# A change to a kernel

A Trainium2 kernel in raw Bass. Each change is traced through the code before it is run; then its result is given, and at the end why.

## The inputs

From the reference program:

~~~python
D_MODEL = 1024
BATCH = 1
SEQ = 256
DEPTH = 2
D_FF = 2816
N_EVEN = (DEPTH + 1) // 2
N_ODD = DEPTH // 2
N_ADA = 9
EPS = 1e-6
NEG_INF = -1e30
Q_BLOCK = 128
CONV_WIDTH = 512
CONV_GROUPS = 8
CONV_TAPS = 3
MLA_HEADS = 8
MLA_NOPE = 64
MLA_ROPE = 32
MLA_V = 64
Q_LORA = 256
KV_LORA = 128
ROPE_THETA = 10000.0
HY_IN = 3 * CONV_WIDTH + Q_LORA + KV_LORA + MLA_ROPE
HY_MIX = CONV_WIDTH + MLA_HEADS * MLA_V
NSA_HEADS = 16
NSA_KV_HEADS = 2
NSA_GROUP = NSA_HEADS // NSA_KV_HEADS
NSA_DK = 64
CMP_BLOCK = 32
CMP_STRIDE = 16
CMP_HID = 128
SLC_BLOCK = 64
N_SEL = 8
WINDOW = 512
FORCE_SCORE = 1e4
NSA_KV_W = 2 * NSA_KV_HEADS * NSA_DK
NSA_IN = NSA_HEADS * NSA_DK + 3 * NSA_KV_W + 3 * NSA_HEADS
N_MIXERS = 2
CONV_WIDTH_2 = 31
N_HEADS = 8
HEAD_DIM = 64
QK_WIDTH = N_HEADS * 2 * HEAD_DIM
V_WIDTH = N_HEADS * 2 * HEAD_DIM
RMS_EPS = 1e-6
SUBLN_EPS = 1e-5
LN_EPS = 1e-5
N_CONV_LAYERS = (DEPTH + 1) // 2
N_ATTN_LAYERS = DEPTH // 2
_drawn_inputs = setup_inputs
def setup_inputs(seed=0):
    out = dict(first_inputs(seed))
    for name, value in second_inputs(seed + 1).items():
        if name != "x":
            out[name + "_2"] = value
    return out
def setup_inputs(seed=0):
    import zlib
    import numpy as np
    out = dict(_drawn_inputs(seed))
    spreads = {}
    factors = {'norm_g': 3.615,
     'hy_q_norm': 8.0,
     'hy_kv_norm': 8.0,
     'nsa_cmp_pe': 21.264,
     'nsa_gate_b': 23.262,
     'attn_lambda_q1_2': 6.694,
     'attn_lambda_q2_2': 3.944,
     'conv_b_pw1_2': 2.667,
     'conv_ln_b_2': 2.809}
    for name, (base, spread) in spreads.items():
        noise = np.random.default_rng([zlib.crc32(name.encode()), seed]).standard_normal(out[name].shape)
        drawn = base * np.exp(spread * noise) if base else spread * noise
        out[name] = __import__('jax').numpy.asarray(drawn.astype(out[name].dtype))
    for name, factor in factors.items():
        out[name] = (out[name] * factor).astype(out[name].dtype)
    return out
~~~

## The kernel

This version passes the check below. Parts that the changes do not touch are left out, as marked.

~~~python
import math
from contextlib import ExitStack
from itertools import groupby
import numpy as np
import concourse.bass as bass
from concourse import mybir
F32 = mybir.dt.float32
F32R = mybir.dt.float32r
BF16 = mybir.dt.bfloat16
I32 = mybir.dt.int32
ALU = mybir.AluOpType
ACT = mybir.ActivationFunctionType
AXX = mybir.AxisListType.X
P = 128
T = 256
TT = T // P
D = 1024
KD = D // P
# ... lines 19 to 21 left out
SLAB = 2048
EPS = 1e-6
# ... lines 24 to 31 left out
def inv_freq():
    half = 16
# ... lines 34 to 36 left out
    at = 0
# ... lines 38 to 66 left out
    def take(self, name, n=1):
        v = self.get(name, 0)
        self[name] = v + n
        return v
def program(nc, x_in, pos_in, vec_in, con_in, ada_in, stream_in, out):
    ctx = ExitStack()
    with ctx:
        def sb(name, shape, dt=F32):
            return ctx.enter_context(nc.sbuf_tensor(name, shape, dt))
        def ps(name, shape):
            return ctx.enter_context(nc.psum_tensor(name, shape, F32))
        def sem(name):
            return ctx.enter_context(nc.semaphore(name))
        raw = [sb(f"raw{s}", [P, SLAB]) for s in range(3)]
        hi = [sb(f"hi{s}", [P, SLAB], F32R) for s in range(3)]
        lo = [sb(f"lo{s}", [P, SLAB], F32R) for s in range(3)]
# ... lines 83 to 85 left out
        hf = sb("hf", [P, KD, T])
        h_hi = sb("h_hi", [P, KD, T], F32R)
        h_lo = sb("h_lo", [P, KD, T], F32R)
        silu = sb("silu", [P, 2 * T])
        gf = sb("gf", [P, 2 * T])
        g_hi = sb("g_hi", [P, 2 * T], F32R)
        g_lo = sb("g_lo", [P, 2 * T], F32R)
        z_hi = sb("z_hi", [P, 2 * T], F32R)
        z_lo = sb("z_lo", [P, 2 * T], F32R)
# ... lines 95 to 100 stand in the diff
        mod = sb("mod", [P, 2 * NADA * KD])
        gain = sb("gain", [P, KD])
        gate = sb("gate", [P, KD])
        gate_bias = sb("gate_bias", [P, KD])
        eps_ = sb("eps", [P, 2])
        ln_eps = sb("ln_eps", [P, 1])
        ident = sb("ident", [P, P])
# ... lines 108 to 121 left out
        kT = sb("kT", [P, KD, T])
# ... lines 123 to 133 left out
        Y = ps("Y", [P, KD, T])
        AB = ps("AB", [P, 2, 512])
        M = ps("M", [P, 512])
        N = ps("N", [P, 512])
# ... lines 138 to 143 left out
        lo_done = [sem(f"lo_done{s}") for s in range(3)]
        used = [sem(f"used{s}") for s in range(3)]
# ... lines 146 to 155 left out
        x_new = sem("x_new")
        sq_ready = sem("sq_ready")
        pair_ready = sem("pair_ready")
        y_ready = sem("y_ready")
        stat_ready = sem("stat_ready")
# ... lines 161 to 167 stand in the diff
        silu_done = sem("silu_done")
        gf_done = sem("gf_done")
        ghi_done = sem("ghi_done")
        glo_done = sem("glo_done")
# ... lines 172 to 191 left out
        p_ready = sem("p_ready")
        t_ready = sem("t_ready")
        pt_ready = sem("pt_ready")
        pv_done = sem("pv_done")
# ... lines 196 to 202 stand in the diff
        maps_ready = sem("maps_ready")
        head_var = sem("head_var")
        head_root = sem("head_root")
        nsa_ot = sem("nsa_ot")
# ... lines 207 to 233 left out
        def mm3(out_, w_hi, w_lo, r_hi, r_lo, start, stop, **kw):
            nc.tensor.matmul(out_, w_hi, r_hi, start=start, stop=False, **kw)
            nc.tensor.matmul(out_, w_hi, r_lo, start=False, stop=False, **kw)
            return nc.tensor.matmul(out_, w_lo, r_hi, start=False, stop=stop, **kw)
        block = ctx.enter_context(nc.Block())
        plan = [("begin",)]
        for n in range(6):
            layer, j = divmod(n, 3)
            plan.append(("norm", n))
            plan.append([("ffn", 2 * layer + j // 2), ("hybrid",) if layer == 0 else ("nsa",)][j == 1])
            plan.append(("add", n))
        plan.append(("final",))
        for n in range(6):
            layer, j = divmod(n, 3)
            plan.append(("norm", 6 + n))
            plan.append([("ffn", 4 + 2 * layer + j // 2), ("conformer",) if layer == 0 else ("diff",)][j == 1])
            plan.append(("add", 6 + n))
        plan.append(("end",))
        NSLAB = sum({"ffn": 3 * NSTEP, "hybrid": 14, "nsa": 16, "conformer": 12, "diff": 16}.get(kind, 0)
# ... lines 253 to 270 stand in the diff
        BANKS = ((0, 1), (2, 3), (4, 5), (6, 7))
        def tail_first(kind, n=6):
            return n % 3 != 1 if kind == "add" else kind == "final" or 0 < n < 6 and n % 3 != 2
        def place(kind, n=6):
            ks = [k for part in (TAIL if tail_first(kind, n) else BANKS) for k in part]
            return {k: i for i, k in enumerate(ks)}
# ... lines 277 to 372 left out
        def pre_gain(n):
            l, j = divmod(n - 6, 3)
            return v("mix_pre", l * KD, KD) if j == 1 else v("ffn_pre", (2 * l + j // 2) * KD, KD)
# ... lines 376 to 381 stand in the diff
        ab_tok = by_token(AB[:, :, :])
        def tok(t_):
            return t_[:, :].rearrange("p (t n) -> p t n", t=TT)
        def result_bank(eng, c, n, b):
            last = c["slab"] - c["ahead"] - 1
            if n % 3 == 1:
                j = last - 3 + b
                eng.wait_ge(used[j % 3], j // 3 + 1)
            elif b < len(TAIL) - 1:
                eng.wait_ge(y_ready, 4 * (n // 3 * 2 + n % 3 // 2) + b + 1)
            else:
                eng.wait_ge(used[last % 3], last // 3 + 1)
        @block.sync
        def _(sp):
            c = Count()
            def load(slot, slab, n):
                if not isinstance(n, int) or n:
                    sp.wait_ge(lo_done[slot], n)
                sp.dma_start(raw[slot][:, :], stream_in[bass.ds(slab, 1), :, :].rearrange("a p n -> (a p) n")
                             ).then_inc(raw_in[slot], 16)
# ... lines 402 to 404 left out
            def load_unit(slot, first, part, n):
                if not isinstance(n, int) or n:
                    sp.wait_ge(lo_done[slot], n)
                sp.dma_start(raw[slot][:, :].rearrange("p (s n) -> p s n", s=2),
                             stream_in[bass.ds(first, 2), :, part * SLAB // 2:(part + 1) * SLAB // 2].rearrange(
                                 "s p n -> p s n")).then_inc(raw_in[slot], 16)
# ... lines 411 to 418 left out
            def begin():
# ... lines 420 to 425 left out
                sp.dma_start(hf[:, :, :].rearrange("p k t -> p (k t)")[:, 0:NCON], con_in).then_inc(con_loaded, 16)
# ... lines 427 to 429 left out
                for n in range(2):
                    half = slice(n * SLAB, (n + 1) * SLAB)
                    sp.dma_start(ada_raw[:, 0, half], ada_in[3, :, half]).then_inc(ada_late[n], 16)
# ... lines 433 to 473 left out
            def end():
                for k in range(0, KD, 2):
                    sp.wait_ge(x_new, c["x_new"] - KD + k + 2)
# ... lines 477 to 485 left out
        def _(pe):
            c = Count()
            def slab():
                j = c.take("slab")
                pe.wait_ge(lo_done[j % 3], j // 3 + 1)
# ... lines 491 to 496 left out
            def keep_warm(n):
                for _ in range(n):
                    nc.tensor.matmul(AB[:, 1, :], zero_b[:, 0:P], zero_b[:, :], start=True, stop=True)
            def begin():
# ... lines 501 to 526 left out
                for j in range(PAIR):
                    for k in range(KD // 2):
                        nc.tensor.matmul(first_bank(3)[:, j * WIDE:(j + 1) * WIDE], w[k][:, j * P:(j + 1) * P],
                                         cact[:, k:k + 1].to_broadcast([P, WIDE]), start=(j == 0 and k == 0), stop=False,
                                         skip_group_check=True)
                spread()
                pe.wait_ge(ada_part, KD // 2)
                for j in range(PAIR):
                    mm = nc.tensor.matmul(first_bank(3)[:, j * WIDE:(j + 1) * WIDE], ada_acc[:, j * P:(j + 1) * P],
                                          one[:, 0:1].to_broadcast([P, WIDE]), start=False, stop=True,
                                          skip_group_check=True)
                mm.then_inc(ada_first, 1)
            def sums(parts, ones_):
                for i, (done, n, sq) in enumerate(parts):
                    pe.wait_ge(done, n)
                    for t in range(TT):
                        mm = nc.tensor.matmul(M[:, t * WIDE:(t + 1) * WIDE], sq[:, t * P:(t + 1) * P], ones_[:, 0:WIDE],
                                              start=(i == 0 and t == 0), stop=(i == len(parts) - 1),
                                              skip_group_check=True)
# ... lines 546 to 560 left out
            def tree_sums(sq, kind, n=6):
                s0, p0, at = c.take("sq", KD), c.take("pair", 3), place(kind, n)
                parts = [(sq_ready, s0 + at[k] + 1, sq[:, k, :]) for k in (4, 5, 6, 7)]
# ... lines 564 to 567 left out
            def stat_tree(sq, kind, n=6):
                tree_sums(sq, kind, n)
                spread(fill=(4, 5))
            def norm(n):
# ... lines 572 to 577 stand in the diff
                        pe.wait_ge(ada_mod, ADA_MIX[1] + 1)
                    stat_tree(hf, "norm", n)
                c.take("h", KD)
            def wait_h(k):
                pe.wait_ge(h_ready, c["h"] - KD + k + 1)
            def unit(slot):
                return [w[slot][:, :].rearrange("p (s k n) -> p k s n", s=2, k=KD // 2) for w in (hi, lo)]
            def mm3_tok(out_, k, t, w_hi, w_lo, start, stop):
                at = slice(t * P, (t + 1) * P)
                nc.tensor.matmul(out_, h_hi[:, k, at], w_hi, start=start, stop=False)
                nc.tensor.matmul(out_, h_hi[:, k, at], w_lo, start=False, stop=False)
                return nc.tensor.matmul(out_, h_lo[:, k, at], w_hi, start=False, stop=stop)
            def up(slot, part):
                w_hi, w_lo = unit(slot)
# ... lines 592 to 595 left out
                mm.then_inc(used[slot], 1)
            def first_up():
                c.take("half")
                js = [c.take("slab") for _ in range(2)]
                for part, j in enumerate(js):
                    pe.wait_ge(lo_done[j % 3], j // 3 + 1)
                    w_hi, w_lo = unit(j % 3)
                    for kk in range(KD // 2):
                        k = part * KD // 2 + kk
                        if k:
                            wait_h(k)
                            for t in range(TT):
                                mm = mm3_tok(y_tok[:, t], k, t, w_hi[:, kk], w_lo[:, kk], False, k == KD - 1)
                            continue
                        pe.wait_ge(hh_ready, c["h"] - KD + 1)
                        for t in range(TT):
                            for w in (w_hi, w_lo):
                                nc.tensor.matmul(y_tok[:, t], h_hi[:, 0, t * P:(t + 1) * P], w[:, 0], start=w is w_hi,
                                                 stop=False)
                        wait_h(0)
                        for t in range(TT):
                            nc.tensor.matmul(y_tok[:, t], h_lo[:, 0, t * P:(t + 1) * P], w_hi[:, 0], start=False,
                                             stop=False)
                    mm.then_inc(used[j % 3], 1)
# ... lines 620 to 626 left out
            def by_chunk(banks):
                js = [c.take("slab") for _ in banks]
                half = c.take("half") + 1
                pe.wait_ge(hh_ready, c["h"] - KD + 1)
                for i, (j, bank) in enumerate(zip(js, banks)):
                    s_ = j % 3
                    pe.wait_ge(*((lo_half, half) if i else (lo_done[s_], j // 3 + 1)))
# ... lines 634 to 638 left out
                for j, bank in zip(js, banks):
                    for cc in range(2):
                        nc.tensor.matmul(bank[:, cc * T:(cc + 1) * T], hi[j % 3][:, cc * P:(cc + 1) * P], h_lo[:, 0, :],
                                         start=False, stop=False, skip_group_check=True)
                for k in range(1, KD):
                    wait_h(k)
                    for i, (j, bank) in enumerate(zip(js, banks)):
                        s_ = j % 3
                        if i == 1 and k == KD // 2:
                            pe.wait_ge(lo_done[s_], j // 3 + 1)
                        for cc in range(2):
                            at = k * 2 * P + cc * P
                            mm = mm3(bank[:, cc * T:(cc + 1) * T], hi[s_][:, at:at + P], lo[s_][:, at:at + P],
                                     h_hi[:, k, :], h_lo[:, k, :], False, k == KD - 1,
# ... lines 653 to 668 stand in the diff
                                 t_hi[:, cc * T:(cc + 1) * T], t_lo[:, cc * T:(cc + 1) * T],
                                 first and n % 2 == 0 and cc == 0, False, skip_group_check=True)
# ... lines 671 to 680 stand in the diff
                ring = step_slots(c.take("slab", 3 * NSTEP - 3))
                def step(i, ada, first=False, last=False):
                    pe.wait_ge(lo_done[ring[0][0]], i + (ring[0][1] + 1))
                    up(ring[0][0], 0)
                    if first:
                        turn_gated(i + g0)
                    pe.wait_ge(lo_done[ring[1][0]], i + (ring[1][1] + 1))
                    up(ring[1][0], 1)
                    pe.wait_ge(lo_done[ring[2][0]], i + (ring[2][1] + 1))
# ... lines 690 to 694 left out
                    down(ring[2][0], first=first, between=behind if last else None)
                    if not last:
                        behind()
                step(1, n_ada > 0, first=True)
# ... lines 699 to 701 left out
                        step(i, ada)
                step(NSTEP - 1, NSTEP - 1 <= n_ada, last=True)
                j = c.take("slab")
                pe.wait_ge(lo_done[j % 3], j // 3 + 1)
# ... lines 706 to 711 stand in the diff
                stat_tree(hf, "final")
            READERS = {"a": read_act, "d": read_dve, "c": cu_done, "y": yc_done, "h": hid_ready, "m": cmp_copied,
                       "g": gate_in, "e": lam_exp}
            def result(*readers):
# ... lines 716 to 722 left out
            def halves(bank):
# ... lines 724 to 727 left out
            def features(outs, paced=False):
                w_hi, w_lo, done = slab()
# ... lines 730 to 737 left out
            def tokens(outs, n, between=None):
                w_hi, w_lo, done = slab()
# ... lines 740 to 751 left out
            def out_product_of(h0):
                parts_of = {}
                def part(j, chunks):
                    if chunks[0] == 0:
                        parts_of[j] = slab()
                    w_hi, w_lo, done = parts_of[j]
                    for k in chunks:
                        pe.wait_ge(h_ready, h0 + k + 1)
# ... lines 760 to 766 left out
            def turn(n_chunks):
                for m in range(n_chunks // 2):
                    bank = result((h_ready, c["h"] + KD - n_chunks + 2 * m + 2))
# ... lines 770 to 776 left out
            def attention(groups, lead, lag, beside=None):
                g0 = c.take("grp", len(groups))
                b0 = c.take("batch", groups[-1]["batch"] + 1)
                def scores(g):
# ... lines 781 to 787 left out
                    if "mask" in gr:
                        bank = score_bank(g, lead)
                        w = gr["room"] if not gr.get("flat") else 2 * gr["room"]
                        for u, (q_ap, k_ap) in enumerate(gr["units"]):
                            nc.tensor.matmul(bank[:, u * w:(u + 1) * w], q_ap, k_ap, start=(u == 0), stop=False,
                                             skip_group_check=True)
# ... lines 794 to 796 left out
                        nc.tensor.matmul(out_, l_ap, r_ap.unsqueeze(1).to_broadcast([P, n, r]), start=False, stop=True,
                                         skip_group_check=True).then_inc(s_ready, 1)
# ... lines 799 to 966 left out
            def nsa():
# ... lines 968 to 1062 left out
                part = out_product_of(c["h"])
# ... lines 1064 to 1074 left out
            def conformer():
# ... lines 1076 to 1097 left out
            def diff():
# ... lines 1099 to 1105 left out
                bank = result("e")
# ... lines 1107 to 1109 left out
                def feature_half(cc):
                    if cc == 0:
                        held["slab"], held["outs"] = slab(), halves(result("d"))
                    w_hi, w_lo, done = held["slab"]
# ... lines 1114 to 1119 left out
                def token_half(t):
                    if t == 0:
                        held["slab"], held["outs"] = slab(), halves(result("a"))
                    w_hi, w_lo, done = held["slab"]
# ... lines 1124 to 1129 left out
                def turn_pair(pair):
                    pe.wait_ge(ot_ready, pair + 1)
                    bank = result((h_ready, c["h"] + 2 * pair + 2))
# ... lines 1133 to 1155 left out
                part = out_product_of(c["h"])
# ... lines 1157 to 1172 left out
        def _(pool):
            c = Count()
            def tree(sq, kind, n=6):
                s0, p0, at = c.take("sq", KD), c.take("pair", 3), place(kind, n)
                pool.wait_ge(sq_ready, s0 + at[1] + 1)
                nc.gpsimd.tensor_tensor(sq[:, 0, :], sq[:, 0, :], sq[:, 1, :], ALU.add).then_inc(pair_ready, 1)
                pool.wait_ge(sq_ready, s0 + at[3] + 1)
                nc.gpsimd.tensor_tensor(sq[:, 2, :], sq[:, 2, :], sq[:, 3, :], ALU.add).then_inc(pair_ready, 1)
                pool.wait_ge(pair_ready, p0 + 2)
                nc.gpsimd.tensor_tensor(sq[:, 0, :], sq[:, 0, :], sq[:, 2, :], ALU.add).then_inc(pair_ready, 1)
            for kind, *a in plan:
                if kind == "conformer" or kind == "norm" and a[0] >= 6:
# ... lines 1185 to 1191 stand in the diff
                if kind == "ffn" and a[0] == 5:
                    pool.wait_ge(x_new, X_BEFORE[8])
                    nc.gpsimd.memset(kz[0:64, :, 1, :], 0.0).then_inc(kz_zeroed, 1)
                    nc.gpsimd.memset(kz[64:128, :, 0, :], 0.0).then_inc(kz_zeroed, 1)
                    pool.wait_ge(kz_zeroed, 2)
        @block.scalar
        def _(act):
            c = Count()
            def link(ins):
                act_n = c.take("link") + 1
                ins.then_inc(act_link, 1)
                act.wait_ge(act_link, act_n)
            def split(slot, n):
                if not isinstance(n, int) or n:
                    act.wait_ge(used[slot], n)
                act.wait_ge(raw_in[slot], n * 16 + 16)
                nc.scalar.activation(hi[slot][:, :], raw[slot][:, :], ACT.Copy).then_inc(hi_done[slot], 1)
# ... lines 1209 to 1214 left out
            def ahead(n=2):
# ... lines 1216 to 1229 left out
            def deviation(eps=eps_):
                act.wait_ge(stat_ready, c.take("stat") + 1)
                nc.scalar.activation(root[:, :], M[:, 0:TT * WIDE:WIDE], ACT.Abs_reciprocal_sqrt, bias=eps[:, 0:1]).then_inc(sqrt_ready, 1)
            def sqrt_table():
                nc.scalar.activation(eps_[:, 1:2], eps_[:, 0:1], ACT.Abs_reciprocal_sqrt)
            def squares(kind, n=6):
                for k, i in place(kind, n).items():
                    if c.get("x_new"):
                        act.wait_ge(x_new, c["x_new"] - KD + i + 1)
                    nc.scalar.activation(hf[:, k, :], x[:, k, :], ACT.Square).then_inc(sq_ready, 1)
            def rope_tables():
                act.wait_ge(rope_in, 1)
                nc.scalar.activation(turns_[96:128, :], qT[96:128, 1, :], ACT.Sin, scale=small[96:128, 3:4])
# ... lines 1243 to 1248 stand in the diff
                        act.wait_ge(x_new, c["x_new"] - KD + k + 1)
                        nc.scalar.activation(h_hi[:, k, :], x[:, k, :], ACT.Copy, scale=g[:, k:k + 1]
                                             ).then_inc(hh_ready, 1)
                        nc.scalar.activation(hf[:, k, :], x[:, k, :], ACT.Square).then_inc(sq_ready, 1)
                    return
                u0 = c.take("u", KD)
                if n:
                    squares("norm", n)
                    deviation()
                for k in range(KD):
                    act.wait_ge(u_ready, u0 + k + 1)
                    if n < 6:
                        nc.scalar.activation(h_hi[:, k, :], hf[:, k, :], ACT.Identity,
                                             bias=modv(n // 3, 3 * (n % 3), k)).then_inc(hh_ready, 1)
                    else:
                        nc.scalar.activation(h_hi[:, k, :], hf[:, k, :], ACT.Copy).then_inc(hh_ready, 1)
            def g_split(g, to=g_hi):
                act.wait_ge(g_turned, g + 1)
                nc.scalar.activation(to[:, :], N[:, :], ACT.Copy).then_inc(ghi_done, 1)
            def ffn(f):
# ... lines 1269 to 1274 left out
                def silu_of(a, slot, n):
                    act.wait_ge(used[slot], n)
                    if f >= 4:
                        for t in range(TT):
                            ins = nc.scalar.activation(silu[:, t * T:(t + 1) * T], a[:, t], ACT.Silu,
                                                       scale=root[:, t:t + 1])
# ... lines 1281 to 1303 left out
                n_ahead = min(2, NSLAB - c["slab"])
                if n_ahead:
# ... lines 1306 to 1308 left out
                    c.take("stat")
                sqrt_table()
                if n_ahead:
                    next_slab()
# ... lines 1313 to 1342 stand in the diff
                deviation()
                c.take("x_new", KD)
            def start_mixer():
                c["base"] = c["slab"] - c["ahead"]
            def ready(j):
                j += c["base"]
                act.wait_ge(used[j % 3], j // 3 + 1)
            def passing(n=1):
                act.wait_ge(res_ready, c.take("passing", n) + n)
            def halves(bank):
                return [bank[:, 0:T], bank[:, T:2 * T]]
            def bank():
# ... lines 1355 to 1360 left out
            def attention(groups, lead, lag, beside=None, evict=None):
                g0 = c.take("grp", len(groups))
                b0 = c.take("batch", groups[-1]["batch"] + 1)
                for s_, gr in enumerate(groups):
# ... lines 1365 to 1383 left out
                    for u in range(gr.get("heads", len(gr["units"]))):
                        at = u * gr["room"]
                        ins = nc.scalar.activation(
                            pr[:, G % 3, at:at + gr["nk"]], score_bank(s_, lead)[:, at:at + gr["nk"]], ACT.Exp,
                            bias=nmax[:, G % 4, u:u + 1], accum_out=to_sums[:, gr["sums"] + u:gr["sums"] + u + 1])
# ... lines 1389 to 1395 left out
            def turn(n_chunks, gain_=None, first=0, own=None):
                for m in range(n_chunks // 2):
                    bk = bank() if own is None else own
                    act.wait_ge(turned, c.take("turned") + 1)
                    for cc in range(2):
                        k = first + 2 * m + cc
                        scale = 1.0 if gain_ is None else gain_
                        nc.scalar.activation(h_hi[:, k, :], halves(bk)[cc], ACT.Copy, scale=scale
                                             ).then_inc(hh_ready, 1)
            def hybrid():
# ... lines 1406 to 1409 left out
                for n, (to, k1) in enumerate(((0, 2), (2, 1))):
# ... lines 1411 to 1414 left out
                    for k in range(k1):
                        nc.scalar.activation(hf[:, to + k, :], vt[:, n, k * T:(k + 1) * T], ACT.Square
                                             ).then_inc(sq_ready, 1)
# ... lines 1418 to 1428 left out
                nc.scalar.activation(root4[:, :], M[:, 0:2 * TT * WIDE:WIDE], ACT.Abs_reciprocal_sqrt, bias=eps_[:, 0:1]
                                     ).then_inc(sqrt_ready, 1)
# ... lines 1431 to 1436 left out
                nc.scalar.activation(z_hi[:, 0:T], hf[:, 3, :], ACT.Copy).then_inc(lat_hi, 1)
# ... lines 1438 to 1638 left out
        def _(dve):
            c = Count()
            def link(ins):
                n = c.take("link") + 1
                ins.then_inc(dve_link, 1)
                dve.wait_ge(dve_link, n)
            def split(slot, n):
                dve.wait_ge(hi_done[slot], n + 1)
                nc.vector.tensor_tensor(lo[slot][:, :], raw[slot][:, :], hi[slot][:, :].bitcast(F32),
                                        ALU.subtract).then_inc(lo_done[slot], 1)
# ... lines 1649 to 1664 left out
            def second_half():
                if "half_of" in c:
                    low_part(c.pop("half_of"), 1)
# ... lines 1668 to 1770 left out
            def root_of(eps, scale=None):
# ... lines 1772 to 1776 left out
                for step in range(3):
# ... lines 1778 to 1782 left out
                    last = step == 2 and scale is None
# ... lines 1784 to 1794 left out
            def root_of_sqrt(eps=EPS):
                c.take("stat")
                vy, tmp, y = var[:, 0:TT], var[:, TT:2 * TT], root[:, :]
# ... lines 1798 to 1806 left out
            def low_half(n, k):
                dve.wait_ge(hh_ready, c["hh"] + k + 1)
                nc.vector.scalar_tensor_tensor(h_lo[:, k, :], x[:, k, :], pre_gain(n)[:, k:k + 1],
                                               h_hi[:, k, :].bitcast(F32), ALU.mult, ALU.subtract).then_inc(h_ready, 1)
            def square_sum(n):
                dve.wait_ge(sq_ready, SQ_DONE["norm", n])
                for m in (KD // 2, KD // 4):
                    link(nc.vector.tensor_tensor(hf[:, 0:m, :], hf[:, 0:m, :], hf[:, m:2 * m, :], ALU.add))
                nc.vector.tensor_tensor(rstd[:, :], hf[:, 0, :], hf[:, 1, :], ALU.add).then_inc(acc_ready, 1)
            def norm(n):
# ... lines 1817 to 1837 left out
                for k in range(KD + 1):
# ... lines 1839 to 1843 left out
                    if k:
                        j = k - 1
                        dve.wait_ge(hh_ready, hh0 + k)
# ... lines 1847 to 1853 left out
                        ins.then_inc(h_ready, 1)
# ... lines 1855 to 1870 left out
            def ffn(f):
# ... lines 1872 to 1900 left out
                step(1, y_tok[:, :, B], False, n_ada > 0, True, first=True)
# ... lines 1902 to 1907 left out
                if c["slab"] < NSLAB:
                    split(c["slab"] % 3, c["slab"] // 3)
                gate_lo(g0 + NSTEP - 1, z_hi, z_lo)
                if n_ada == NSTEP - 1:
# ... lines 1912 to 1917 stand in the diff
                j0 = c["slab"]
                n_ahead = min(2, NSLAB - j0)
                def gates_():
                    if n < 6:
                        if c.get("last_mod"):
                            mod_out(c.pop("last_mod"))
                        dve.wait_ge(ada_mod, c["mod"])
                        g_src = modv(n // 3, 3 * (n % 3) + 2, 0, KD)
                    else:
# ... lines 1927 to 1937 stand in the diff
                    if n_ahead:
                        split(j0 % 3, j0 // 3)
                def second_low():
# ... lines 1941 to 1946 stand in the diff
                        result_bank(dve, c, n, b)
                    else:
                        dve.wait_ge(sq_ready, SQ_DONE["add", n] - KD + at[parts[b][-1]] + 1)
                    for k in parts[b]:
                        if n < 6:
                            nc.vector.scalar_tensor_tensor(x[:, k, :], Y[:, k, :], gate[:, k:k + 1], x[:, k, :],
                                                           ALU.mult, ALU.add).then_inc(x_new, 1)
                        else:
                            nc.vector.tensor_scalar(hf[:, k, :], Y[:, k, :], gate[:, k:k + 1],
                                                    gate_bias[:, k:k + 1] if n == 7 else None, ALU.mult,
                                                    *([ALU.add] if n == 7 else [])).then_inc(yg_ready, 1)
                if n % 3 == 1:
# ... lines 1959 to 1969 left out
                    if n >= 6:
                        second_half()
                        out_of(2)
                        out_of(3)
                else:
                    gates_()
                    for b in range(5 if n < 6 else 4):
                        out_of(b)
                    second_low()
                c["slab"] += n_ahead
                c["ahead"] = n_ahead
                if n < 6:
# ... lines 1982 to 1996 stand in the diff
                        j = max(k - 1, 0)
                        dve.wait_ge(dve_link, c["link"] - (1 if 0 < k < KD else 0))
                        nc.vector.tensor_tensor(x[:, j, :], x[:, j, :], hf[:, j, :], ALU.add).then_inc(x_new, 1)
                    if n + 1 in DEFERRED and k >= 2:
                        low_half(n + 1, k - 2)
                    if n + 1 in DEFERRED and k == 4:
                        second_half()
            def final():
                c.take("x_new", KD)
                root_of_sqrt()
                dve.wait_ge(rstd_ready, c["stat"] - c.get("unspread", 0))
                for k in range(KD + 1):
                    if k < KD:
                        nc.vector.scalar_tensor_tensor(x[:, k, :], x[:, k, :], v("final_g", k), N[:, 0:T],
                                                       ALU.mult, ALU.mult).then_inc(x_new, 1)
# ... lines 2012 to 2017 left out
            def ready(j):
                j += c["base"]
                dve.wait_ge(used[j % 3], j // 3 + 1)
            def passing(n=1):
                dve.wait_ge(res_ready, c.take("passing", n) + n)
            def bank():
# ... lines 2024 to 2070 left out
            def turn(n_chunks, gain_=None, first=0, own=None):
                for m in range(n_chunks // 2):
                    bk = bank() if own is None else own
                    dve.wait_ge(hh_ready, c["hh"] - KD + first + 2 * m + 2)
                    for cc in range(2):
# ... lines 2076 to 2082 left out
                        ins.then_inc(h_ready, 1)
            def hybrid():
# ... lines 2085 to 2095 left out
                vh, tmp = var[:, 0:2 * TT], var[:, 2 * TT:4 * TT]
                dve.wait_ge(sqrt_ready, c.take("sqrt") + 1)
# ... lines 2098 to 2449 left out
        for half in range(2):
# ... lines 2451 to 2481 left out
        for half in range(2):
# ... lines 2483 to 2509 left out
    for name, (_, n) in VEC.items():
# ... lines 2511 to 2534 left out
~~~

## The check

Each version is built for the chip and then run in the instruction-level simulator with its race detector on. The run must end, and the outputs must be finite and agree with the reference within bounds. A version can fail by a data race, a semaphore race, a deadlock, NaN or inf, wrong values, a read of memory that it has not written, or a refusal by the build. The simulator fills memory that was never written with NaN and refuses most reads of bytes that still belong to an earlier tile.

## Change 1, to the kernel above

~~~diff
--- before.py
+++ after.py
@@ -95,6 +95,7 @@
         rstd = sb("rstd", [P, T])
         root = sb("root", [P, TT])
         root4 = sb("root4", [P, 2 * TT])
+        half_sq = sb("half_sq", [P, 2 * TT])
         var = sb("var", [P, 8])
         vec = sb("vec", [P, NVEC])
         cact = sb("cact", [P, 8])
@@ -161,7 +162,6 @@
         root_ready = sem("root_ready")
         rstd_ready = sem("rstd_ready")
         u_ready = sem("u_ready")
-        gate_set = sem("gate_set")
         lo_half = sem("lo_half")
         hh_ready = sem("hh_ready")
         h_ready = sem("h_ready")
@@ -196,7 +196,15 @@
         o_read = sem("o_read")
         sqrt_ready = sem("sqrt_ready")
         yg_ready = sem("yg_ready")
-        yg_last = sem("yg_last")
+        half_squared = sem("half_squared")
+        token_var = sem("token_var")
+        token_root = sem("token_root")
+        yt_act = sem("yt_act")
+        yt_dve = sem("yt_dve")
+        yt_turned = sem("yt_turned")
+        x_half = sem("x_half")
+        hh_half = sem("hh_half")
+        h_half = sem("h_half")
         acc_ready = sem("acc_ready")
         g_turned = sem("g_turned")
         ot_ready = sem("ot_ready")
@@ -253,18 +261,18 @@
                     for kind, *_ in plan)
         SQ_DONE, n_sq = {}, 0
         for kind, *a in plan:
-            if kind in ("norm", "final", "conformer") or kind == "add" and a[0] >= 6:
+            if kind in ("norm", "final", "conformer") or kind == "add" and a[0] in (7, 10):
                 n_sq += KD
             elif kind == "hybrid":
                 n_sq += 3
-            if kind == "norm" or kind == "add" and a[0] >= 6:
+            if kind == "norm" or kind == "add" and a[0] in (7, 10):
                 SQ_DONE[kind, a[0]] = n_sq
         X_BEFORE, YG_BEFORE, n_x, n_yg = {}, {}, 0, 0
         for kind, *a in plan:
             if kind == "add":
                 X_BEFORE[a[0]], YG_BEFORE[a[0]] = n_x, n_yg
-                if a[0] >= 6:
-                    n_yg += KD - (a[0] % 3 != 1)
+                if a[0] in (7, 10):
+                    n_yg += KD
             if kind in ("add", "final"):
                 n_x += KD
         TAIL = ((KD - 2,), (0, 1), (2, 3), (4, 5), (KD - 1,))
@@ -376,6 +384,15 @@
         def y_bank(b):
             return Y[:, 2 * b:2 * b + 2, :].rearrange("p k t -> p (k t)")
         ysq = kT
+        BY_TOKEN = (6, 8, 9, 11)
+        def pair_of(t_, q):
+            return t_[:, 2 * q:2 * q + 2, :].rearrange("p k t -> p (k t)")
+        def token_bank(eng, c, n, q):
+            if q < 3:
+                eng.wait_ge(y_ready, 16 + 3 * BY_TOKEN.index(n) + q + 1)
+            else:
+                last = c["slab"] - c["ahead"] - 1
+                eng.wait_ge(used[last % 3], last // 3 + 1)
         def by_token(banks):
             return banks.rearrange("p t (s n) -> p t s n", s=2)
         y_tok = by_token(Y[:, 0:2 * TT, :].rearrange("p (t s) n -> p t (s n)", t=TT))
@@ -572,6 +589,7 @@
                 if n in DEFERRED:
                     c.take("sq", KD)
                 elif n >= 6:
+                    pe.wait_ge(x_new, X_BEFORE[6] + KD)
                     stat(KD, ones[1024])
                 elif n:
                     if n == 2:
@@ -653,16 +671,12 @@
                                      skip_group_check=True)
                         if k == KD - 1:
                             mm.then_inc(used[s_], 1)
-            def down(slot, t_hi=g_hi, t_lo=g_lo, first=False, last=None, between=None):
+            def down_features(slot, t_hi=g_hi, t_lo=g_lo, first=False, last=None, between=None):
                 for i, n in enumerate(range(KD) if last is None else [k for part in TAIL for k in part]):
                     if i == KD // 2 and between:
                         between()
                     if last is not None and n == KD - 1:
-                        if last < 6:
-                            pe.wait_ge(x_new, X_BEFORE[last] + 1)
-                        else:
-                            pe.wait_ge(sq_ready, SQ_DONE["add", last] - KD + 1)
-                            pe.wait_ge(yg_ready, YG_BEFORE[last] + 1)
+                        pe.wait_ge(x_new, X_BEFORE[last] + 1)
                     for cc in range(2):
                         at = cc * D + n * P
                         mm = mm3(Y[:, n, :], hi[slot][:, at:at + P], lo[slot][:, at:at + P],
@@ -671,10 +685,55 @@
                     if last is not None and n in (KD - 2, 1, 3, 5):
                         mm.then_inc(y_ready, 1)
                 mm.then_inc(used[slot], 1)
+            def down_tok(slot, t_hi=g_hi, t_lo=g_lo, first=False, last=None, between=None):
+                for q in range(2 * TT):
+                    t, b = divmod(q, 2)
+                    if q == TT and between:
+                        between()
+                    for cc in range(2):
+                        at, col = cc * T + t * P, slice(cc * D + b * 512, cc * D + b * 512 + 512)
+                        mm = mm3(y_bank(q), t_hi[:, at:at + P], t_lo[:, at:at + P], hi[slot][:, col], lo[slot][:, col],
+                                 first and cc == 0, False, skip_group_check=True)
+                    if last is not None and q < 3:
+                        mm.then_inc(y_ready, 1)
+                mm.then_inc(used[slot], 1)
+            def turn_tokens(n, t):
+                i = BY_TOKEN.index(n)
+                for b, bank in enumerate((M, N)):
+                    pe.wait_ge((yt_act, yt_dve)[b], 2 * i + t + 1)
+                    if t:
+                        pe.wait_ge(x_half, KD * i + KD // 2 * (b + 1))
+                    for kk in range(KD // 2):
+                        mm = nc.tensor.transpose(bank[:, kk * P:(kk + 1) * P],
+                                                 pair_of(kT, 2 * t + b)[:, kk * P:(kk + 1) * P], ident[:, :])
+                    mm.then_inc(yt_turned, 1)
+            def first_up_by_token(n):
+                c.take("half")
+                js = [c.take("slab") for _ in range(2)]
+                for t in range(TT):
+                    for part, j in enumerate(js):
+                        if t == 0:
+                            pe.wait_ge(lo_done[j % 3], j // 3 + 1)
+                        w_hi, w_lo = unit(j % 3)
+                        for kk in range(KD // 2):
+                            k = part * KD // 2 + kk
+                            if t:
+                                wait_h(k)
+                            else:
+                                pe.wait_ge(h_half, k + 1)
+                            mm = mm3_tok(y_tok[:, t], k, t, w_hi[:, kk], w_lo[:, kk], k == 0, k == KD - 1)
+                        if t:
+                            mm.then_inc(used[j % 3], 1)
+                        elif part == 0:
+                            turn_tokens(n, 1)
             def ffn(f):
                 q0, n_ada = ADA_FFN.get(f, (0, 0))
                 g0 = c.take("g", NSTEP)
-                first_up()
+                down = down_tok if f >= 4 else down_features
+                if f == 6:
+                    first_up_by_token(8)
+                else:
+                    first_up()
                 if f >= 4:
                     sums([(acc_ready, c.take("acc") + 1, rstd)], ones[1024])
                     c.take("stat")
@@ -706,6 +765,13 @@
                 pe.wait_ge(glo_done, g0 + NSTEP)
                 down(j % 3, z_hi, z_lo, last=f // 2 * 3 + f % 2 * 2)
             def add(n):
+                if n in BY_TOKEN:
+                    keep_warm(4)
+                    turn_tokens(n, 0)
+                    if n != 8:
+                        keep_warm(5)
+                        turn_tokens(n, 1)
+                    return
                 if n >= 6:
                     stat_tree(ysq, "add", n)
             def final():
@@ -1185,7 +1251,7 @@
                     c.take("sq", KD)
                 elif kind in ("norm", "final"):
                     tree(hf, kind, *a)
-                elif kind == "add" and a[0] >= 6:
+                elif kind == "add" and a[0] in (7, 10):
                     tree(ysq, kind, *a)
                 elif kind == "hybrid":
                     c.take("sq", 3)
@@ -1243,6 +1309,20 @@
                 nc.scalar.activation(turns_[64:96, :], qT[64:96, 3, :], ACT.Sin).then_inc(rope_ready, 1)
             def norm(n):
                 c.take("hh", KD)
+                if n == 9:
+                    g = pre_gain(n)
+                    for t in range(TT):
+                        for k in range(KD):
+                            if t:
+                                act.wait_ge(x_new, c["x_new"] - KD + k + 1)
+                            else:
+                                act.wait_ge(x_half, KD + k + 1)
+                            at = slice(t * P, (t + 1) * P)
+                            nc.scalar.activation(h_hi[:, k, at], x[:, k, at], ACT.Copy, scale=g[:, k:k + 1]
+                                                 ).then_inc(hh_ready if t else hh_half, 1)
+                            if t:
+                                nc.scalar.activation(hf[:, k, :], x[:, k, :], ACT.Square).then_inc(sq_ready, 1)
+                    return
                 if n in DEFERRED:
                     g = pre_gain(n)
                     for k in range(KD):
@@ -1313,30 +1393,44 @@
                 c["ahead"] = n_ahead
             def add(n):
                 c.take("x_new", KD)
+                if n in BY_TOKEN:
+                    i = BY_TOKEN.index(n)
+                    def squared(q):
+                        token_bank(act, c, n, q)
+                        nc.scalar.activation(pair_of(hf, q), y_bank(q), ACT.Square, accum_out=half_sq[:, q:q + 1]
+                                             ).then_inc(half_squared, 1)
+                    def token_deviation(t):
+                        act.wait_ge(token_var, 2 * i + t + 1)
+                        nc.scalar.activation(root[:, t:t + 1], var[:, t:t + 1], ACT.Abs_reciprocal_sqrt,
+                                             bias=eps_[:, 0:1]).then_inc(sqrt_ready, 1)
+                    def first_half(t):
+                        act.wait_ge(token_root, 2 * i + t + 1)
+                        nc.scalar.activation(pair_of(kT, 2 * t), y_bank(2 * t), ACT.Copy, scale=root[:, t:t + 1]
+                                             ).then_inc(yt_act, 1)
+                    squared(0)
+                    squared(1)
+                    token_deviation(0)
+                    squared(2)
+                    first_half(0)
+                    squared(3)
+                    token_deviation(1)
+                    first_half(1)
+                    return
                 if n >= 6:
                     last = c["slab"] - c["ahead"] - 1
-                    for b, ks in enumerate(TAIL if n % 3 != 1 else BANKS):
-                        if n % 3 == 1:
-                            if b:
-                                j = c.take("slab")
-                                if b < 3:
-                                    split(j % 3, j // 3)
-                                else:
-                                    c["slab"] = j
-                            j = last - 3 + b
-                            act.wait_ge(used[j % 3], j // 3 + 1)
-                        else:
-                            result_bank(act, c, n, b)
+                    for b, ks in enumerate(BANKS):
+                        if b:
+                            j = c.take("slab")
+                            if b < 3:
+                                split(j % 3, j // 3)
+                            else:
+                                c["slab"] = j
+                        j = last - 3 + b
+                        act.wait_ge(used[j % 3], j // 3 + 1)
                         for k in ks:
                             bias = v("b_pw2", k) if n == 7 else 0.0
                             nc.scalar.activation(ysq[:, k, :], Y[:, k, :], ACT.Square, bias=bias).then_inc(sq_ready, 1)
-                    if n % 3 == 1:
-                        c["ahead"] = 2
-                    else:
-                        act.wait_ge(gate_set, c.take("gate_set") + 1)
-                        k = KD - 1
-                        nc.scalar.activation(hf[:, k, :], Y[:, k, :], ACT.Copy, scale=gate[:, k:k + 1]
-                                             ).then_inc(yg_last, 1)
+                    c["ahead"] = 2
                     deviation()
             def final():
                 squares("final")
@@ -1912,6 +2006,65 @@
                     c["last_mod"] = q0 + NSTEP - 2
                 if n_ada:
                     c["mod"] = q0 + n_ada
+            def by_token_add(n):
+                i = BY_TOKEN.index(n)
+                def variance(t):
+                    dve.wait_ge(half_squared, 4 * i + 2 * t + 2)
+                    nc.vector.tensor_scalar(var[:, t:t + 1], half_sq[:, 2 * t:2 * t + 1], half_sq[:, 2 * t + 1:2 * t + 2],
+                                            1.0 / D, ALU.add, ALU.mult).then_inc(token_var, 1)
+                def newton(t):
+                    vh, vy, tmp, y = var[:, t:t + 1], var[:, 2 + t:3 + t], var[:, 4 + t:5 + t], root[:, t:t + 1]
+                    dve.wait_ge(sqrt_ready, c.take("sqrt") + 1)
+                    link(nc.vector.scalar_tensor_tensor(vy, vh, EPS, y, ALU.add, ALU.mult))
+                    link(nc.vector.scalar_tensor_tensor(tmp, vy, -0.5, y, ALU.mult, ALU.mult))
+                    nc.vector.scalar_tensor_tensor(y, tmp, 1.5, y, ALU.add, ALU.mult).then_inc(token_root, 1)
+                def second(t):
+                    dve.wait_ge(token_root, 2 * i + t + 1)
+                    nc.vector.tensor_scalar(pair_of(kT, 2 * t + 1), y_bank(2 * t + 1), root[:, t:t + 1], None, ALU.mult
+                                            ).then_inc(yt_dve, 1)
+                def residual(t, *ks):
+                    for k in ks:
+                        b, kk = divmod(k, KD // 2)
+                        dve.wait_ge(yt_turned, 4 * i + 2 * t + b + 1)
+                        at = slice(t * P, (t + 1) * P)
+                        nc.vector.scalar_tensor_tensor(x[:, k, at], (M, N)[b][:, kk * P:(kk + 1) * P], gate[:, k:k + 1],
+                                                       x[:, k, at], ALU.mult, ALU.add).then_inc(x_new if t else x_half, 1)
+                def low(t, *ks):
+                    if n != 8:
+                        return
+                    for k in ks:
+                        at = slice(t * P, (t + 1) * P)
+                        dve.wait_ge(*((hh_ready, c["hh"] + k + 1) if t else (hh_half, k + 1)))
+                        nc.vector.scalar_tensor_tensor(h_lo[:, k, at], x[:, k, at], pre_gain(n + 1)[:, k:k + 1],
+                                                       h_hi[:, k, at].bitcast(F32), ALU.mult, ALU.subtract
+                                                       ).then_inc(h_ready if t else h_half, 1)
+                variance(0)
+                newton(0)
+                second(0)
+                residual(0, 0, 1)
+                variance(1)
+                low(0, 0)
+                residual(0, 2, 3)
+                low(0, 1)
+                newton(1)
+                second(1)
+                if n == 8:
+                    second_half()
+                low(0, 2, 3)
+                for k in range(4, KD):
+                    residual(0, k)
+                    if k > 4:
+                        low(0, k - 1)
+                low(0, KD - 1)
+                for k in range(KD + 1):
+                    if k < KD:
+                        residual(1, k)
+                    if k:
+                        low(1, k - 1)
+                        if n == 9:
+                            low_half(n + 1, k - 1)
+                    if k == 3:
+                        second_half()
             def add(n):
                 c.take("x_new", KD)
                 half = 0.5 if n % 3 != 1 else 1.0
@@ -1927,11 +2080,7 @@
                         l, j = divmod(n - 6, 3)
                         g_src = v("mix_post", l * KD, KD) if j == 1 else v("ffn_post", (2 * l + j // 2) * KD, KD)
                     ins = nc.vector.tensor_scalar(gate[:, :], g_src, half, None, ALU.mult)
-                    if n >= 6 and n % 3 != 1:
-                        ins.then_inc(gate_set, 1)
-                        dve.wait_ge(gate_set, c.take("gate_set") + 1)
-                    else:
-                        link(ins)
+                    link(ins)
                     if n == 7:
                         link(nc.vector.tensor_tensor(gate_bias[:, :], gate[:, :], v("b_pw2", 0, KD), ALU.mult))
                 def first_low():
@@ -1941,6 +2090,13 @@
                     if n_ahead:
                         low_part(j0 + 1, 0)
                         c["half_of"] = j0 + 1
+                if n in BY_TOKEN:
+                    gates_()
+                    second_low()
+                    c["slab"] += n_ahead
+                    c["ahead"] = n_ahead
+                    by_token_add(n)
+                    return
                 parts, at = TAIL if n % 3 != 1 else BANKS, place("add", n)
                 def out_of(b):
                     if n < 6:
@@ -1982,15 +2138,9 @@
                     return
                 root_of_sqrt()
                 dve.wait_ge(rstd_ready, c["stat"] - c.get("unspread", 0))
-                by_act = n % 3 != 1
-                if by_act:
-                    c.take("by_act")
                 for k in range(KD + 2):
                     if k < KD:
-                        if by_act and k == KD - 1:
-                            dve.wait_ge(yg_last, c["by_act"])
-                        else:
-                            dve.wait_ge(yg_ready, YG_BEFORE[n] + at[k] + 1)
+                        dve.wait_ge(yg_ready, YG_BEFORE[n] + at[k] + 1)
                         nc.vector.tensor_tensor(hf[:, k, :], hf[:, k, :], N[:, 0:T], ALU.mult).then_inc(dve_link, 1)
                         c.take("link")
                     if k == 0 or 2 <= k <= KD:
~~~

### Trace

1. The hunks in order.
- New SBUF tensor `half_sq` [P, 4].
- Semaphore `gate_set` removed.
- `yg_last` removed; `half_squared`, `token_var`, `token_root`, `yt_act`, `yt_dve`, `yt_turned`, `x_half`, `hh_half`, `h_half` added.
- `SQ_DONE` and `YG_BEFORE` count adds 7 and 10 only.
- `BY_TOKEN = (6, 8, 9, 11)`, `pair_of`, `token_bank` (waits on `y_ready` or `used`).
- PE `norm`: wait on `x_new` before `stat`.
- `down` becomes `down_features`; new `down_tok` (Y banks), `turn_tokens` (kT into M, N), `first_up_by_token`.
- PE `add`: `keep_warm` on AB bank 1, then `turn_tokens`.
- Pool: `tree(ysq)` for adds 7 and 10 only.
- ACT `norm(9)` by halves; ACT `add` by token (hf, half_sq, root, kT).
- DVE `by_token_add` (var, root, kT, x, h_lo); `gate_set` and `yg_last` waits removed.

2. Removed waits. The increments and waits of `gate_set` and `yg_last` leave together on ACT and DVE. Pool, PE `stat_tree`, and ACT's squares all keep adds 7 and 10, which agrees with `SQ_DONE`. PE and DVE both skip `spread` and `root_of_sqrt` at by-token adds, and DVE's `newton` takes `sqrt` twice for ACT's two `token_deviation` increments. These counts pair up.

3. `y_ready`. `down_features` increments four times in each of ffn 0 to 3, giving 16. `down_tok` increments for q = 0, 1, 2: ffn 4 gives 17 to 19, ffn 7 gives 26 to 28. `token_bank` waits 16 + 3i + q + 1: 17 to 19 for i = 0, 26 to 28 for i = 3. They match.

4. PSUM banks of Y. `y_bank(q)` is 512 fp32, one bank. `first and cc == 0` starts each bank once. ACT reads bank q after `token_bank`, while PE writes higher banks. DVE's `second(0)` reads bank 1 after `half_squared` ≥ 4i + 2, so after ACT's `squared(1)` completed; ACT then touches banks 2, 0, 3, 2. `second(1)` reads bank 3 after `half_squared` ≥ 4i + 4. No bank is shared by two engines at once.

5. M and N. `yt_turned` gains four per add; waits 4i + 2t + b + 1 match. `turn_tokens(n, 1)` waits `x_half` ≥ 8i + 4 for M and 8i + 8 for N; `residual(0, ·)` increments `x_half` in order k = 0..7. That closes the overwrite. Could it deadlock at n = 8? PE runs part 0 of t = 0 on `h_half` 1..4, then waits `x_half` 12 and 16; DVE's `low(0, k)` needs only `hh_half`, which ACT gives on `x_half` ≥ 8 + k + 1 (i = 1). No cycle forms. The transpose reads fp32 SBUF and writes a [P, P] PSUM slice, which is legal.

6. `first_up_by_token` writes `y_tok[:, 0]`, 1024 columns of Y, banks 0 and 1, after `h_half` ≥ 1. That follows `yt_turned`, hence `yt_act` and `yt_dve` for t = 0. `y_tok[:, 1]` (banks 2, 3) comes after `turn_tokens(8, 1)`, which waited for both t = 1 readers. The operand form of `mm3_tok` is the one `first_up` uses, and the Y accesses are ordered.

7. `root` and `var`. ACT writes `root[:, t]` after `token_var`; DVE reads after `sqrt_ready`; both readers wait `token_root`. `half_sq[:, q]` is written by `squared(q)` before `variance` reads it; its rewrite at the next add follows a long PE chain. Mean square is (a + b)/D with `EPS` added in both places. One question remains: the ACT accumulator is used without a named reset, as in `attention`; the Trainium skill does not say more, and it is left as a small risk.

8. `gate`. `gates_()` writes and `link`s before `residual` reads `gate[:, k]`. After the transpose features lie on partitions, so the per-partition scale is correct.

9. `hf` is a new destination: `squared(q)` writes `pair_of(hf, q)`, that is chunks 2q and 2q + 1, incrementing `half_squared`. Earlier readers of `hf` (`square_sum`, `stat`, the DVE low halves) precede the ffn's down matmuls and so `y_ready`. The later writers are the question.
- After add 8, ACT `norm(9)` writes `hf[:, k, :]` at t = 1 after `x_new`, which follows `variance(1)` and `half_squared` ≥ 8. It also reads `x[:, k, :]`, both halves of which are done by then.
- After add 9, `if n == 9: low_half(n + 1, k - 1)` shows norm 10 on the deferred path. ACT squares into `hf[:, k, :]` after `x_new` ≥ base + k + 1, which comes from `residual(1, k)`, after `variance(1)`. Ordered.
- After add 6, norm 7 is not deferred, as the new PE wait on `X_BEFORE[6] + KD` shows. ACT runs `squares("norm", 7)` with the same `x_new` waits, so these writes are ordered too.

10. `x` readers on DVE. `low(0, 0)` reads `x[:, 0, 0:128]` after `hh_half` ≥ 1, which ACT gave after `x_half`; ordered through ACT. For add 9, `low_half(10, j)` reads `x[:, j, :]` after `hh_ready`, given after `x_new`. `c["hh"]` is not yet advanced for norm n + 1 in either case, as in the unchanged `low_half`. DVE's `norm` body is left out.

11. The PE wait in `norm(7)`. `x_new` ≥ `X_BEFORE[6] + KD` is the eighth `residual(1, ·)`, after which DVE has finished reading M and N; `stat` then writes M. For norm 10 the PE only takes counts (`c.take("sq", KD)` and `c.take("h", KD)`); the first use of M or N in `diff` follows `h_ready` waits in lines left out. In ffn 6, `sums` writes M after `acc_ready`, which follows all eight squares and so all `x_new`. Ordered.

12. `kT` as staging. ACT writes chunks 0–1 and 4–5, DVE 2–3 and 6–7, and PE reads each after `yt_act` or `yt_dve` ≥ 2i + t + 1. Earlier uses as `ysq` at adds 7 and 10 ended before the following ffn. Pool's `memset` of `kz` runs in ffn 5, before add 8; whether `kz` aliases `kT` is decided in lines left out, and no line shown says so.

13. Slab splitting. The by-token DVE path calls `second_low()`, which writes the first half of `lo[(j0+1) % 3]`; its wait lies partly in lines left out and is unchanged. `second_half()` runs once, since `half_of` is popped: after `second(1)` for n = 8, at k = 3 otherwise. PE at n = 8 waits `lo_done` of part 1 after `turn_tokens(8, 1)`; DVE issued that half before `low(0, 2, 3)`, so it arrives.

14. `keep_warm` writes AB bank 1 after the last `down`, which waited `glo_done` ≥ g0 + NSTEP, later than the last reads of AB that feed the gated product. The end of the kernel waits `x_new` by pairs, given at t = 1, after both halves.

15. Forecast. No fault is found in the printed lines. The riskiest new access is the t = 1 transpose into M and N while DVE reads them, closed by `pe.wait_ge(x_half, KD * i + KD // 2 * (b + 1))`. The remaining risk is a race in the left-out parts of `norm` and `diff`. The version is expected to pass.

Verdict before the run: it passes the check (chance of passing: 62 in 100).

### Result

The version deadlocked.

~~~text
DeadlockException: Deadlock detected!
simulate(): machine quiescent with 56 timeline(s) still parked — deadlock:
  core 0 I-10150: parked on SemWait { wait: SyncWait { sync_type: semaphore, id: 173, ant_name: Some("token_root"), wait_mode: sem_ge_imm, wait_value: Some(4), wait_reg: None }, receive_overhead_ns: 8 }
  core 0 I-13123: parked on SemWait { wait: SyncWait { sync_type: semaphore, id: 178, ant_name: Some("hh_half"), wait_mode: sem_ge_imm, wait_value: Some(1), wait_reg: None }, receive_overhead_ns: 7 }
[cut]
~~~

## Trying a fix

In add 8 (i = 1), token_root ≥ 4 is the t = 1 wait, and hh_half ≥ 1 is the wait of low(0, 0). The message is cut and names no engine, but the order shows a cycle. The change's by_token_add calls low(0, 0) before newton(1), so DVE parks on hh_half. ACT gives hh_half only in norm(9), after add(8) ends with first_half(1), which waits token_root 4. The fourth increment comes from newton(1), behind low(0, 0). Step 5 missed that ACT must finish add(8) first. low(0, 1), also before newton(1), repeats the slip. A repair must place newton(1) ahead of every low. Reordering DVE suffices and leaves ACT's sequence whole. Adds 6, 9 and 11 return from low at once.

~~~diff
--- before.py
+++ after.py
@@ -2044,12 +2044,10 @@
                 residual(0, 0, 1)
                 variance(1)
-                low(0, 0)
                 residual(0, 2, 3)
-                low(0, 1)
                 newton(1)
                 second(1)
                 if n == 8:
                     second_half()
-                low(0, 2, 3)
+                low(0, 0, 1, 2, 3)
                 for k in range(4, KD):
                     residual(0, k)
~~~

newton(1) now needs only ACT's token_deviation(1), which follows squared(3) and no low half. ACT can then finish first_half(1) and enter norm(9), whose first four hh_half increments need x_half 9 to 12, already supplied by residual(0, 0, 1) and residual(0, 2, 3). Every count and h_half's order stay the same. The risk is a fault after add 8 that the deadlock hid, in ffn 6 or in left-out parts of norm and diff. Chance of passing: 76 in 100.

The patched version passed the check.

The pass confirms that the patched order ends the deadlock and that the check finds no second fault behind it; the version was not run on a chip. The patch cures the fault. It gives up starting `low(0, 0)` and `low(0, 1)` before `newton(1)`. "A repair must place newton(1) ahead of every low" is too strong: ACT could instead round chunks 0 and 1 before `first_half(1)`.

## Why change 1 failed

The rule comes from the code: each `wait_ge` holds back all that follows it on its engine, so a wait is safe only if nothing that leads to its increment stands behind it. Before the change, the `low_half` calls in DVE's `add` came in its last loop, after all that ACT's `add` needed. A chip would hang too (not run): the Trainium skill, Debugging Trainium Hangs, names unsatisfiable semaphore waits as a cause.

The trace in hindsight. Step 5 went wrong at "DVE's `low(0, k)` needs only `hh_half`, which ACT gives on `x_half` ≥ 8 + k + 1 (i = 1). No cycle forms." It did not list what precedes `norm(9)` on ACT. The diff prints `first_half(1)` as the last call of ACT's by-token branch, and DVE's order `low(0, 0)`, `residual(0, 2, 3)`, `low(0, 1)`, `newton(1)`. Setting the two side by side shows the cycle. Step 13's "so it arrives" is false for the same reason: at n = 8 `second_half()` stands behind `low(0, 0)` on DVE and is never issued.

Step 6 miscounted: `y_tok` spans `Y[:, 0:2 * TT, :]`, 4 × 256 = 1024 columns in all. So `y_tok[:, 0]` is 512 columns in bank 0 and `y_tok[:, 1]` is bank 1, not "banks 2, 3". Its ordering conclusion holds in the patched version.

To carry over. When a raw Bass change adds or moves a wait on a semaphore that another engine increments, list every wait that precedes that increment on the other engine, and follow each back through the engines that meet it. Confirm that none of them needs an instruction that stands behind the new wait.
